# Part of the weight-residual splitting moved from a GpSimd subtract to a ScalarE negated copy plus an accumulating DMA

A Trainium2 kernel in raw Bass, reviewed for correctness before it was run.

## The reference

~~~python
import jax, jax.numpy as jnp
from jax import lax
import numpy as np
D_MODEL = 2048
BATCH = 1
SEQ = 256
DEPTH = 2
HEAD_DIM = 128
N_Q_HEADS = 8
N_KV_HEADS = 2
GQA_GROUP = N_Q_HEADS // N_KV_HEADS
N_MEM_HEADS = 4
MEM_TOKENS = 256
SGU_GROUPS = 4
SGU_CHUNK = 128
Q_BLOCK = 128
GRID_W = 64
ROPE_THETA = 10000.0
N_BRANCH = 3
EPS = 1e-6
D_FF = -(-8 * D_MODEL // (3 * 256)) * 256
SGU_WIDTH = SGU_GROUPS * HEAD_DIM
Q_WIDTH = N_Q_HEADS * HEAD_DIM
KV_WIDTH = N_KV_HEADS * HEAD_DIM
MEM_WIDTH = N_MEM_HEADS * HEAD_DIM
GATE_WIDTH = N_BRANCH * D_MODEL
IN_WIDTH = 2 * SGU_WIDTH + Q_WIDTH + 2 * KV_WIDTH + MEM_WIDTH + GATE_WIDTH
SPLIT_IDX = [2 * SGU_WIDTH,
             2 * SGU_WIDTH + Q_WIDTH,
             2 * SGU_WIDTH + Q_WIDTH + KV_WIDTH,
             2 * SGU_WIDTH + Q_WIDTH + 2 * KV_WIDTH,
             2 * SGU_WIDTH + Q_WIDTH + 2 * KV_WIDTH + MEM_WIDTH]
kernel_name = "hybrid_gated_sgu_gqa_memxattn_encoder"
def rms_norm(x, g):
    xf = x.astype(jnp.float32)
    y = xf * lax.rsqrt(jnp.mean(xf * xf, axis=-1, keepdims=True) + EPS)
    return (y * g.astype(jnp.float32)).astype(x.dtype)
def axial_rope_tables(rows):
    half = HEAD_DIM // 2
    inv = ROPE_THETA ** (-jnp.arange(0, half, 2, dtype=jnp.float32) / half)
    r = jnp.repeat(jnp.arange(rows, dtype=jnp.float32), GRID_W)
    c = jnp.tile(jnp.arange(GRID_W, dtype=jnp.float32), rows)
    ar = r[:, None] * inv[None, :]
    ac = c[:, None] * inv[None, :]
    return (jnp.cos(ar), jnp.sin(ar), jnp.cos(ac), jnp.sin(ac))
def rotate(x, cos, sin):
    x1, x2 = jnp.split(x, 2, axis=-1)
    cos = cos.astype(x.dtype)
    sin = sin.astype(x.dtype)
    return jnp.concatenate([x1 * cos - x2 * sin, x2 * cos + x1 * sin], axis=-1)
def apply_axial_rope(x, tabs):
    cos_r, sin_r, cos_c, sin_c = tabs
    half = HEAD_DIM // 2
    return jnp.concatenate([rotate(x[..., :half], cos_r, sin_r),
                            rotate(x[..., half:], cos_c, sin_c)], axis=-1)
def block_gqa(q, k, v):
    B, KV, G, S, Dh = q.shape
    nb = S // Q_BLOCK
    qb = q.reshape(B, KV, G, nb, Q_BLOCK, Dh).transpose(3, 0, 1, 2, 4, 5)
    scale = Dh ** -0.5
    def one_block(qblk):
        s = jnp.einsum('bkgqd,bksd->bkgqs', qblk, k).astype(jnp.float32) * scale
        p = jax.nn.softmax(s, axis=-1).astype(v.dtype)
        return jnp.einsum('bkgqs,bksd->bkgqd', p, v)
    o = lax.map(one_block, qb)
    return o.transpose(1, 2, 3, 0, 4, 5).reshape(B, KV, G, S, Dh)
def hybrid_layer(x, mem, tabs, norm_mix, w_in, gate_b, sgu_norm, sgu_w, sgu_b,
                 q_norm, k_norm, mem_norm, w_mem_kv, mq_norm, mk_norm,
                 w_br_sgu, w_br_attn, w_br_mem, w_out, norm_ffn, w_gate_up, w_down):
    B, S, D = x.shape
    M = mem.shape[1]
    h = rms_norm(x, norm_mix)
    z = h @ w_in
    z_sgu, zq, zk, zv, zmq, zg = jnp.split(z, SPLIT_IDX, axis=-1)
    zs = jax.nn.gelu(z_sgu, approximate=False)
    u, vs = jnp.split(zs, 2, axis=-1)
    vs = rms_norm(vs.reshape(B, S, SGU_GROUPS, HEAD_DIM), sgu_norm)
    vc = vs.reshape(B, S // SGU_CHUNK, SGU_CHUNK, SGU_GROUPS, HEAD_DIM)
    sp = jnp.einsum('gpq,bnqgc->bnpgc', sgu_w, vc) + sgu_b.T[None, None, :, :, None]
    y_sgu = u * sp.reshape(B, S, SGU_WIDTH)
    q = zq.reshape(B, S, N_Q_HEADS, HEAD_DIM).transpose(0, 2, 1, 3)
    k = zk.reshape(B, S, N_KV_HEADS, HEAD_DIM).transpose(0, 2, 1, 3)
    v = zv.reshape(B, S, N_KV_HEADS, HEAD_DIM).transpose(0, 2, 1, 3)
    q = apply_axial_rope(rms_norm(q, q_norm), tabs)
    k = apply_axial_rope(rms_norm(k, k_norm), tabs)
    o = block_gqa(q.reshape(B, N_KV_HEADS, GQA_GROUP, S, HEAD_DIM), k, v)
    y_attn = o.reshape(B, N_Q_HEADS, S, HEAD_DIM).transpose(0, 2, 1, 3).reshape(B, S, Q_WIDTH)
    mkv = rms_norm(mem, mem_norm) @ w_mem_kv
    mk, mv = jnp.split(mkv, 2, axis=-1)
    mk = rms_norm(mk.reshape(B, M, N_MEM_HEADS, HEAD_DIM), mk_norm).transpose(0, 2, 1, 3)
    mv = mv.reshape(B, M, N_MEM_HEADS, HEAD_DIM).transpose(0, 2, 1, 3)
    mq = rms_norm(zmq.reshape(B, S, N_MEM_HEADS, HEAD_DIM), mq_norm).transpose(0, 2, 1, 3)
    ms = jnp.einsum('bhqd,bhmd->bhqm', mq, mk).astype(jnp.float32) * (HEAD_DIM ** -0.5)
    mp = jax.nn.softmax(ms, axis=-1).astype(mv.dtype)
    mo = jnp.einsum('bhqm,bhmd->bhqd', mp, mv)
    y_mem = mo.transpose(0, 2, 1, 3).reshape(B, S, MEM_WIDTH)
    g = jax.nn.sigmoid((zg.reshape(B, S, N_BRANCH, D) + gate_b).astype(jnp.float32)).astype(x.dtype)
    y = (g[:, :, 0] * (y_sgu @ w_br_sgu)
         + g[:, :, 1] * (y_attn @ w_br_attn)
         + g[:, :, 2] * (y_mem @ w_br_mem))
    x = x + y @ w_out
    a, b = jnp.split(rms_norm(x, norm_ffn) @ w_gate_up, 2, axis=-1)
    return x + (jax.nn.silu(a) * b) @ w_down
def setup_inputs(seed: int = 0) -> dict:
    key = jax.random.key(seed)
    ks = jax.random.split(key, 24)
    f32 = jnp.float32
    def nrm(k, shape, fan_in):
        return jax.random.normal(k, shape, f32) * (fan_in ** -0.5)
    def gain(k, shape):
        return 1.0 + 0.05 * jax.random.normal(k, shape, f32)
    L = DEPTH
    return {
        "x": jax.random.normal(ks[0], (BATCH, SEQ, D_MODEL), f32),
        "mem": jax.random.normal(ks[1], (BATCH, MEM_TOKENS, D_MODEL), f32),
        "norm_mix": gain(ks[2], (L, D_MODEL)),
        "w_in": nrm(ks[3], (L, D_MODEL, IN_WIDTH), D_MODEL),
        "gate_b": 0.01 * jax.random.normal(ks[4], (L, N_BRANCH, D_MODEL), f32),
        "sgu_norm": gain(ks[5], (L, HEAD_DIM)),
        "sgu_w": nrm(ks[6], (L, SGU_GROUPS, SGU_CHUNK, SGU_CHUNK), SGU_CHUNK),
        "sgu_b": 1.0 + 0.05 * jax.random.normal(ks[7], (L, SGU_GROUPS, SGU_CHUNK), f32),
        "q_norm": gain(ks[8], (L, HEAD_DIM)),
        "k_norm": gain(ks[9], (L, HEAD_DIM)),
        "mem_norm": gain(ks[10], (L, D_MODEL)),
        "w_mem_kv": nrm(ks[11], (L, D_MODEL, 2 * MEM_WIDTH), D_MODEL),
        "mq_norm": gain(ks[12], (L, HEAD_DIM)),
        "mk_norm": gain(ks[13], (L, HEAD_DIM)),
        "w_br_sgu": nrm(ks[14], (L, SGU_WIDTH, D_MODEL), SGU_WIDTH),
        "w_br_attn": nrm(ks[15], (L, Q_WIDTH, D_MODEL), Q_WIDTH),
        "w_br_mem": nrm(ks[16], (L, MEM_WIDTH, D_MODEL), MEM_WIDTH),
        "w_out": nrm(ks[17], (L, D_MODEL, D_MODEL), D_MODEL),
        "norm_ffn": gain(ks[18], (L, D_MODEL)),
        "w_gate_up": nrm(ks[19], (L, D_MODEL, 2 * D_FF), D_MODEL),
        "w_down": nrm(ks[20], (L, D_FF, D_MODEL), D_FF),
    }
def reference(x, mem, norm_mix, w_in, gate_b, sgu_norm, sgu_w, sgu_b, q_norm, k_norm,
              mem_norm, w_mem_kv, mq_norm, mk_norm, w_br_sgu, w_br_attn, w_br_mem,
              w_out, norm_ffn, w_gate_up, w_down):
    rows = x.shape[1] // GRID_W
    tabs = axial_rope_tables(rows)
    for l in range(DEPTH):
        x = hybrid_layer(x, mem, tabs, norm_mix[l], w_in[l], gate_b[l], sgu_norm[l], sgu_w[l],
                         sgu_b[l], q_norm[l], k_norm[l], mem_norm[l], w_mem_kv[l], mq_norm[l],
                         mk_norm[l], w_br_sgu[l], w_br_attn[l], w_br_mem[l], w_out[l],
                         norm_ffn[l], w_gate_up[l], w_down[l])
    return x
_drawn_inputs = setup_inputs
def setup_inputs(seed=0):
    import zlib
    import numpy as np
    out = dict(_drawn_inputs(seed))
    spreads = {}
    factors = {'gate_b': 8.0,
     'q_norm': 8.0,
     'k_norm': 8.0,
     'mem_norm': 8.0,
     'mq_norm': 8.0,
     'mk_norm': 8.0}
    for name, (base, spread) in spreads.items():
        noise = np.random.default_rng([zlib.crc32(name.encode()), seed]).standard_normal(out[name].shape)
        drawn = base * np.exp(spread * noise) if base else spread * noise
        out[name] = __import__('jax').numpy.asarray(drawn.astype(out[name].dtype))
    for name, factor in factors.items():
        out[name] = (out[name] * factor).astype(out[name].dtype)
    return out
~~~

## The kernel before

This version passed the check below.

Parts that the change does not touch are left out, as marked.

~~~python
from contextlib import ExitStack
import numpy as np
import concourse.bass as bass
from concourse import mybir
F32 = mybir.dt.float32
F32R = mybir.dt.float32r
I32 = mybir.dt.int32
ALU = mybir.AluOpType
ACT = mybir.ActivationFunctionType
AX_X = mybir.AxisListType.X
P = 128
DEPTH = 2
D = 2048
SEQ = 256
TB = SEQ // P
HD = 128
N_Q, N_KV, N_MEM = 8, 2, 4
GROUP = N_Q // N_KV
N_HEADS = N_MEM + N_Q
SGU_G = 4
D_FF = 5632
N_BRANCH = 3
EPS = 1e-6
GRID_W = 64
ROPE_THETA = 10000.0
SCALE = float(HD) ** -0.5
COLS = 512
KT = D // P
UNIT_KT = 4
HALF_KT = 2
UNIT = UNIT_KT * COLS
HALF = HALF_KT * COLS
NC = D // COLS
FULL = KT // HALF_KT
RAW_SLOTS = 4
DMA_RING = 2048
SPLIT_SLOTS = 4
ACT_GROUPS = D_FF // COLS
PART = 4
LAST = ACT_GROUPS - 2 * PART
SQ = 32
QUADS = P // SQ
MEMROW_UNIT, XT_UNIT, X_UNIT = RAW_SLOTS + 2, RAW_SLOTS + 3, 3 * RAW_SLOTS
TR_Y0 = 6 + NC
U_AT, U_OUT = 18, 38
MEM_V_KT, KV_V_KT = 10, 14
PARTS = ((0, PART), (PART, PART), (2 * PART, LAST))
EARLY = NC - 1
X_ACC = (0, 1, 2, 0)
WARM_UP = 5
SEED = float(0x5F3759DF)
# ... lines 52 to 81 left out
N_UNITS = (2 * KT + 6 * KT + 3 * NC * KT + NC * (4 + 4 + 8) + NC * KT + 2 * ACT_GROUPS * KT
           + NC * D_FF // P) // UNIT_KT
MEM_UNIT = N_UNITS - 3 * NC * PART
FFN_ORDER = [("a", 0)]
# ... lines 86 to 89 left out
FFN_ACC = {name: (2, 0, 1)[i % 3] for i, name in enumerate(FFN_ORDER)}
LAST_ACC = FFN_ACC[len(PARTS) - 1, NC - 1]
V_MEM, V_MIX, V_FFN, V_MQ, V_MK, V_SGUB = 0, KT, 2 * KT, 3 * KT, 3 * KT + 1, 3 * KT + 2
N_VEC = V_SGUB + SGU_G
HEADS_AT = 8 * FULL
POOL_FROM, POOL_TO = HEADS_AT + (NC + 1 + 9) * FULL, HEADS_AT + (NC + 1 + 9 + 2 + NC) * FULL + 12
BIAS_FREE = [HEADS_AT + FULL * c + 4 for c in range(1, NC + 1)]
for c_ in range(NC - 1):
    BIAS_FREE += [HEADS_AT + FULL * (5 + 3 * c_) + 4, HEADS_AT + FULL * (5 + 3 * c_) + 11]
def on_pool(h):
    r = h % (2 * N_UNITS)
    return r % 4 == 0 and POOL_FROM <= r < POOL_TO
POOL_HALVES = [h for h in range(DEPTH * 2 * N_UNITS) if on_pool(h)]
def pool_before(h):
    return sum(1 for p_ in POOL_HALVES if p_ < h)
class Counts:
# ... lines 106 to 111 left out
def trunk(nc, weights, x_in, xT_in, mem_in, memT_in, vecs_in, gains_in, sguT_in, rope_in, bias_in, out):
    with ExitStack() as ctx:
        def sb(name, shape, dt=F32):
            return ctx.enter_context(nc.sbuf_tensor(name, shape, dt))
        def psum(name, shape):
            return ctx.enter_context(nc.psum_tensor(name, shape, F32))
        def sem(name):
            return ctx.enter_context(nc.semaphore(name))
        raw = sb("raw", [P, RAW_SLOTS, UNIT])
        w_hi = sb("w_hi", [P, SPLIT_SLOTS, HALF], F32R)
        w_lo = sb("w_lo", [P, SPLIT_SLOTS, HALF], F32R)
        a_hi = sb("a_hi", [P, KT, SEQ], F32R)
        a_lo = sb("a_lo", [P, KT, SEQ], F32R)
# ... lines 125 to 127 left out
        y = sb("y", [P, TB * D])
        rows = sb("rows", [P, 6, TB, COLS])
        mem_v = sb("mem_v", [P, TB, COLS])
        mem_kT = sb("mem_kT", [P, N_MEM, SEQ])
        mem_qT = sb("mem_qT", [P, N_MEM, SEQ])
        kT = sb("kT", [P, N_KV, SEQ])
        qT = sb("qT", [P, N_Q, SEQ])
        prob_b = sb("prob_b", [P, TB, SEQ])
        rope = sb("rope", [P, 2, TB, HD])
        turns = sb("turn", [P, 4, TB, HD])
        vecs_all = sb("vecs_all", [P, DEPTH, N_VEC])
        ident = sb("ident", [P, P])
        bias = sb("bias", [P, 2, COLS])
        stats = sb("stats", [P, 192])
        R_U, R_V, R_KV, R_MQ, R_Q = 0, 1, 2, 3, 4
        R_MK, R_TMP = R_Q, R_Q + 1
        y_rows = y[:, :].rearrange("p (t n) -> p t n", t=TB)
        xT = x[:, :, :].rearrange("p t d -> p (t d)").rearrange("p (k s) -> p k s", k=KT)
        memT = y[:, :].rearrange("p (k s) -> p k s", k=KT)
        mem_rows = rows[:, 0:4, :, :].rearrange("p a t n -> p (a t n)").rearrange("p (t n) -> p t n", t=TB)
        uT = rows[:, R_V, :, :].rearrange("p t n -> p (t n)").rearrange("p (k s) -> p k s", k=SGU_G)
        yT = [rows[:, r, :, :].rearrange("p t n -> p (t n)").rearrange("p (k s) -> p k s", k=4)
              for r in (R_MQ, R_KV, R_Q, R_TMP)]
        v_rows = rows[:, R_KV, :, N_KV * HD:COLS]
        sguT = qT[:, 0:2, :].rearrange("p a b -> p (a b)")
        gains = qT[:, 2:4, :].rearrange("p a b -> p (a b)")[:, 0:3 * HD]
        rs_mem, rs_x, rs_ffn = stats[:, 0:2], stats[:, 2:4], stats[:, 4:6]
        ss_mem, ss_x, ss_sum = stats[:, 6:8], stats[:, 8:10], stats[:, 10:12]
        ss_ffn = stats[:, 12:20].rearrange("p (t c) -> p t c", t=TB)
        ss, rs, newton, guess = stats[:, 20:28], stats[:, 28:36], stats[:, 140:164], stats[:, 164:188]
        kv_ss, q_ss = stats[:, 112:116], stats[:, 116:140]
        q_scale = stats[:, 52:76].rearrange("p (g t h) -> p g t h", g=3, t=TB)
        top = stats[:, 76:80].rearrange("p (b t) -> p b t", t=TB)
        low = stats[:, 80:84].rearrange("p (b t) -> p b t", t=TB)
        den = stats[:, 84:88].rearrange("p (b t) -> p b t", t=TB)
        inv = stats[:, 88:92].rearrange("p (b t) -> p b t", t=TB)
        roles = [((a_hi, a_lo), (b_hi, b_lo)), ((b_hi, b_lo), (a_hi, a_lo))]
        acc = [psum(f"acc{i}", [P, TB, COLS]) for i in range(3)]
        tr = psum("tr", [P, 4, SEQ])
        scores = acc[2]
        pT_ps = tr[:, 0:2, :]
        oT_ps = tr[:, 2:4, :]
        raw_loaded = [sem(f"raw_loaded{s}") for s in range(RAW_SLOTS)]
        hi_ready, lo_ready, half_used = sem("hi_ready"), sem("lo_ready"), sem("half_used")
        pool_lo = sem("pool_lo")
        taken = [sem(f"taken{i}") for i in range(3)]
        tr_done, tr_free = sem("tr_done"), sem("tr_free")
        op_hi = sem("op_hi")
        heads_turned, u_turned = sem("heads_turned"), sem("u_turned")
        mem_ready, head_ready = sem("mem_ready"), sem("head_ready")
        rows_ready = sem("rows_ready")
        sig_ready = sem("sig_ready")
        sgu_done, sums_done, rs_ready = sem("sgu_done"), sem("sums_done"), sem("rs_ready")
        mem_loaded = [sem(f"mem_loaded{s}") for s in range(FULL)]
        second_loaded = [sem(f"second_loaded{s}") for s in range(RAW_SLOTS)]
        quarter_loaded, first_hi, first_ready = sem("quarter_loaded"), sem("first_hi"), sem("first_ready")
        first_op = sem("first_op")
        tail_ready = sem("tail_ready")
        y_turned, y_ready = sem("y_turned"), sem("y_ready")
        xT_loaded, h_ready = sem("xT_loaded"), sem("h_ready")
        x_loaded, memrow_loaded = sem("x_loaded"), sem("memrow_loaded")
        vecs_loaded, rope_loaded, layer_loaded = sem("vecs_loaded"), sem("rope_loaded"), sem("layer_loaded")
        bias_loaded, bias_used = [sem("bias_loaded0"), sem("bias_loaded1")], sem("bias_used")
        ident_ready = sem("ident_ready")
        scored, low_ready, exp_done = sem("scored"), sem("low_ready"), sem("exp_done")
        inv_ready, prob_ready = sem("inv_ready"), sem("prob_ready")
        pT_done, pT_hi, pT_ready, oT_done = sem("pT_done"), sem("pT_hi"), sem("pT_ready"), sem("oT_done")
        v_hi_ready, v_ready, u_ready = sem("v_hi_ready"), sem("v_ready"), sem("u_ready")
        stored, x_final = sem("stored"), sem("x_final")
        load_step = sem("load_step")
        def prob(a):
            return rows[:, R_Q, :, 0:SEQ] if a % 2 == 0 else prob_b[:, :, :]
        def probT(m, a):
            return m[:, TB * (a % 2):TB * (a % 2) + TB, :]
        def value_kt(a):
            return MEM_V_KT + a if a < N_MEM else KV_V_KT + (a - N_MEM) // GROUP
        def by_token(m, kt0, heads):
            return m[:, kt0:kt0 + heads, :].rearrange("p h (t d) -> p t h d", t=TB)
        def by_value_head(v):
            return v.rearrange("p t (h d) -> p t h d", d=HD)
        def head_kt(a):
            return SGU_G + a
        def columns(c):
            return slice(c * COLS, (c + 1) * COLS) if isinstance(c, int) else bass.ds(c * COLS, COLS)
        def kts(j):
            return slice(4 * j, 4 * j + 4) if isinstance(j, int) else bass.ds(j * 4, 4)
        block = ctx.enter_context(nc.Block())
        @block.sync
        def _(sp):
            stream = weights.rearrange("l u p n -> (l u) p n")
            def load_memory(s):
                kt = slice(s * HALF_KT, (s + 1) * HALF_KT)
                sp.dma_start(memT[:, kt, :], memT_in[:, kt, :]).then_inc(mem_loaded[s], 16)
            def load_unit(u):
                s = u % RAW_SLOTS
                freed = 2 * (u - RAW_SLOTS) + 2
                sp.wait_ge(lo_ready, freed - pool_before(freed))
                if on_pool(freed - 2):
                    sp.wait_ge(pool_lo, pool_before(freed))
                sp.dma_start(raw[:, s, :], stream[u]).then_inc(raw_loaded[s], 16)
            sp.dma_start(raw[:, 0, 0:COLS], stream[0, :, 0:COLS]).then_inc(raw_loaded[0], 16)
            sp.dma_start(raw[:, 0, COLS:HALF], stream[0, :, COLS:HALF]).then_inc(quarter_loaded, 16)
            for s in range(RAW_SLOTS):
                if s > 0:
                    sp.dma_start(raw[:, s, 0:HALF], stream[s, :, 0:HALF]).then_inc(raw_loaded[s], 16)
                    load_memory(2 * s)
                sp.dma_start(raw[:, s, HALF:], stream[s, :, HALF:]).then_inc(second_loaded[s], 16)
                if s > 0:
                    load_memory(2 * s + 1)
            for u in range(RAW_SLOTS, DEPTH * N_UNITS):
                if u == MEMROW_UNIT:
                    sp.dma_start(mem_rows, mem_in.rearrange("b (t p) d -> p (b t) d", p=P)).then_inc(memrow_loaded, 16)
                if u == XT_UNIT:
                    sp.dma_start(xT, xT_in).then_inc(xT_loaded, 16)
                if u == X_UNIT:
                    sp.wait_ge(h_ready, NC)
                    sp.dma_start(x[:, :, :], x_in.rearrange("b (t p) d -> p (b t) d", p=P)).then_inc(x_loaded, 16)
                if u == MEM_UNIT:
                    sp.wait_ge(tr_done, TR_Y0)
                    for s in range(FULL):
                        load_memory(s)
                load_unit(u)
            out_rows = out.rearrange("b (t p) d -> p (b t) d", p=P)
            for c in range(NC - 1):
                sp.wait_ge(x_final, c + 1)
                sp.dma_start(out_rows[:, :, columns(c)], x[:, :, columns(c)]).then_inc(stored, 16)
            sp.wait_ge(x_final, NC)
            sp.dma_start(out_rows[:, 0, columns(NC - 1)], x[:, 0, columns(NC - 1)]).then_inc(stored, 16)
            sp.wait_ge(x_final, NC + 1)
            sp.dma_start(out_rows[:, 1, D - COLS:D - COLS // 2], x[:, 1, D - COLS:D - COLS // 2]).then_inc(stored, 16)
            sp.wait_ge(stored, 16 * (NC - 1 + TB + 1))
        @block.gpsimd
        def _(pool):
            n = Counts()
            pool.memset(prob_b[:, :, :], 0.0).then_inc(ident_ready, 1)
            pool.memset(ident[:, :], 0.0).then_inc(ident_ready, 1)
            pool.wait_ge(ident_ready, 2)
            pool.affine_select(out=ident[:, :], in_=ident[:, :], compare_op=ALU.not_equal, fill=1.0,
                               base=0, pattern=[[-1, P]], channel_multiplier=1).then_inc(ident_ready, 1)
            def load_bias(k, layer):
                pool.wait_ge(bias_used, n.at("bias", 1))
                pool.sem_inc(load_step, 1)
                pool.dma_start(bias[:, k % 2, :], bias_in[layer, k:k + 1, :].to_broadcast([P, COLS])
                               ).then_inc(bias_loaded[k % 2], 16)
                n.add("bias")
            def scale_head(a):
                pool.wait_ge(inv_ready, n.at("head", 1))
                pool.tensor_tensor(prob(a), prob(a), inv[:, a % 2, :].unsqueeze(2).to_broadcast([P, TB, SEQ]),
                                   ALU.mult).then_inc(prob_ready, 1)
                n.add("head")
            def split_to(position):
                while n.n.get("half", 0) < position:
                    h = n.n.get("half", 0)
                    if on_pool(h):
                        pool.wait_ge(hi_ready, h + 1)
                        pool.tensor_tensor(w_lo[:, h % SPLIT_SLOTS, :],
                                           raw[:, h // 2 % RAW_SLOTS, h % 2 * HALF:(h % 2 + 1) * HALF],
                                           w_hi[:, h % SPLIT_SLOTS, :].bitcast(F32), ALU.subtract
                                           ).then_inc(pool_lo, 1)
                    n.add("half")
            pool.wait_ge(half_used, FULL)
            pool.sem_inc(load_step, 1)
            pool.dma_start(rope[:, :, :, :], rope_in).then_inc(rope_loaded, 16)
            for layer in range(DEPTH):
                pool.wait_ge(scored, n.at("head", 1))
                pool.sem_inc(load_step, 1)
                pool.dma_start(sguT, sguT_in[layer]).then_inc(layer_loaded, 16)
                pool.dma_start(gains, gains_in[layer].to_broadcast([P, 3 * HD])).then_inc(layer_loaded, 16)
                load_bias(0, layer)
                load_bias(1, layer)
                at = layer * 2 * N_UNITS
                for a in range(N_HEADS):
                    split_to(at + HEADS_AT + 2 * a + 10)
                    scale_head(a)
                    if a in (3, 7, 11):
                        load_bias(2 + a // 4, layer)
                for k in range(5, N_BRANCH * NC):
                    split_to(at + BIAS_FREE[k - 2] + 1)
                    load_bias(k, layer)
                split_to(at + 2 * N_UNITS)
        @block.tensor
        def _(pe):
            n = Counts()
            def half(acc_i, hi, lo, kt, first, last):
                at = n.at("half")
                slot = at % SPLIT_SLOTS
                for k in range(HALF_KT):
                    if at == 0 and k == 0:
                        pe.wait_ge(first_op, 1)
                        pe.wait_ge(first_ready, 1)
                    elif k == 0 and on_pool(at):
                        pe.wait_ge(pool_lo, pool_before(at + 1))
                    elif k == 0 or at == 0:
                        pe.wait_ge(lo_ready, at + 1 - pool_before(at + 1))
                    if at == 0 and k == 1:
                        pe.wait_ge(mem_ready, 1)
                    wh = w_hi[:, slot, k * COLS:(k + 1) * COLS]
                    wl = w_lo[:, slot, k * COLS:(k + 1) * COLS]
                    for t in range(TB):
                        o = acc[acc_i][:, t, :]
                        tok = slice(t * P, (t + 1) * P)
                        pe.matmul(o, hi[:, kt + k, tok], wh, start=first and k == 0, stop=False)
                        pe.matmul(o, hi[:, kt + k, tok], wl, start=False, stop=False)
                        mm = pe.matmul(o, lo[:, kt + k, tok], wh, start=False, stop=last and k == HALF_KT - 1)
                mm.then_inc(half_used, 1)
                n.add("half")
            def last_pair(acc_i, hi, lo, kt):
                at = n.at("half")
                for t in range(TB):
                    o = acc[acc_i][:, t, :]
                    tok = slice(t * P, (t + 1) * P)
                    for h in range(2):
                        if t == 0:
                            pe.wait_ge(lo_ready, at + h + 1 - pool_before(at + h + 1))
                        for k in range(HALF_KT):
                            wh = w_hi[:, (at + h) % SPLIT_SLOTS, columns(k)]
                            wl = w_lo[:, (at + h) % SPLIT_SLOTS, columns(k)]
                            row = kt + h * HALF_KT + k
                            pe.matmul(o, hi[:, row, tok], wh, start=False, stop=False)
                            pe.matmul(o, hi[:, row, tok], wl, start=False, stop=False)
                            mm = pe.matmul(o, lo[:, row, tok], wh, start=False, stop=h == 1 and k == HALF_KT - 1)
                    if t == 0:
                        mm.then_inc(tail_ready, 1)
                mm.then_inc(half_used, 2)
                n.add("half", 2)
            def chunk(acc_i, hi, lo, halves=FULL, kt=0, first=0, upto=None, need=()):
                if first == 0:
                    pe.wait_ge(taken[acc_i], n.at(f"acc{acc_i}", 1))
                    n.add(f"acc{acc_i}")
                for h in range(first, halves if upto is None else upto):
                    if h in need:
                        pe.wait_ge(tr_free, n.at("tr", 1 - need[h]))
                    half(acc_i, hi, lo, kt + h * HALF_KT, h == 0, h == halves - 1)
            def transposes(src, blocks=4):
                pe.wait_ge(tr_free, n.at("tr", 1))
                for b in range(blocks):
# ... lines 364 to 422 left out
            for layer in range(DEPTH):
                A, B = roles[layer]
# ... lines 425 to 499 left out
                chunk(second, *A, first=2 * EARLY)
                for p, (j0, groups) in enumerate(PARTS):
                    for j in range(j0, j0 + groups):
                        if j > 0:
                            chunk(FFN_ACC["b", j], *A)
                        n.add("tr")
                        if j + 1 < ACT_GROUPS:
                            chunk(FFN_ACC["a", j + 1], *A)
                    acc_of = [FFN_ACC[p, c] for c in range(NC)]
                    if groups == PART:
                        chunk(acc_of[0], *B, need={0: 1, 6: 0})
                        for c in range(1, NC):
                            chunk(acc_of[c], *B)
                    else:
                        halves = 2 * groups
                        chunk(acc_of[0], *B, halves=halves, upto=halves - 2, need={0: 1})
                        chunk(acc_of[1], *B, halves=halves, upto=halves - 2)
                        chunk(acc_of[0], *B, halves=halves, first=halves - 2, need={halves - 2: 0})
                        chunk(acc_of[1], *B, halves=halves, first=halves - 2)
                        for c in range(2, NC):
                            if layer < DEPTH - 1 or c < NC - 1:
                                chunk(acc_of[c], *B, halves=halves)
                            else:
                                chunk(acc_of[c], *B, halves=halves, upto=halves - 2)
                                last_pair(acc_of[c], *B, (halves - 2) * HALF_KT)
        @block.scalar
        def _(act):
            n = Counts()
            act.dma_start(vecs_all[:, :, :], vecs_in).then_inc(vecs_loaded, 16)
            for s in range(2):
                kt = slice(s * HALF_KT, (s + 1) * HALF_KT)
                act.dma_start(memT[:, kt, :], memT_in[:, kt, :]).then_inc(mem_loaded[s], 16)
            def split(halves):
                for _ in range(halves):
                    h = n.n.get("half", 0)
                    slot, part = h // 2 % RAW_SLOTS, h % 2
                    if part == 0:
                        act.wait_ge(raw_loaded[slot], 16 * (h // (2 * RAW_SLOTS) + 1))
                    elif h < 2 * RAW_SLOTS:
                        act.wait_ge(second_loaded[slot], 16)
                    if h >= SPLIT_SLOTS:
                        act.wait_ge(half_used, h - SPLIT_SLOTS + 1)
                    act.activation(w_hi[:, h % SPLIT_SLOTS, :], raw[:, slot, part * HALF:(part + 1) * HALF],
                                   ACT.Copy).then_inc(hi_ready, 1)
                    n.add("half")
            def chunk_done(lead):
                act.wait_ge(half_used, n.at("half", -lead))
            def wait_tr():
                n.add("tr")
                act.wait_ge(tr_done, n.at("tr"))
            def op_gain(hi, kt0, gain):
                wait_tr()
                for k in range(kt0, kt0 + 4):
                    last = act.activation(hi[:, k, :], tr[:, k - kt0, :], ACT.Copy,
                                          scale=vecs_all[:, layer, gain + k:gain + k + 1])
                last.then_inc(op_hi, 1)
            def op_first(kt0):
                for k in range(kt0, kt0 + 4):
                    last = act.activation(a_hi[:, k, :], xT[:, k, :], ACT.Copy,
                                          scale=vecs_all[:, 0, V_MIX + k:V_MIX + k + 1])
                last.then_inc(op_hi, 1)
            def op_mem(of, s):
                act.wait_ge(mem_loaded[s], 16 * (of + 1))
                for kt in range(s * HALF_KT, (s + 1) * HALF_KT):
                    last = act.activation(roles[of][1][0][:, kt, :], memT[:, kt, :], ACT.Copy,
                                          scale=vecs_all[:, of, V_MEM + kt:V_MEM + kt + 1])
                last.then_inc(op_hi, 1)
            def op_plain(hi):
                wait_tr()
                act.activation(hi, tr[:, :, :], ACT.Copy).then_inc(op_hi, 1)
            def turn_out(dst, scale=1.0, blocks=4):
                wait_tr()
                act.activation(dst, tr[:, 0:blocks, :], ACT.Copy, scale=scale).then_inc(tr_free, 1)
            def take_out(acc_i, r, func, sums=None, spare=None):
                chunk_done(4)
                if sums is not None:
                    heads = sums.shape[1] // TB
                    for t in range(TB):
                        for g in range(heads):
                            act.activation(rows[:, spare, t, g * HD:(g + 1) * HD],
                                           acc[acc_i][:, t, g * HD:(g + 1) * HD], ACT.Square,
                                           scale=rs_x[:, t:t + 1], accum_out=sums[:, t * heads + g:t * heads + g + 1])
                for t in range(TB):
                    last = act.activation(rows[:, r, t, :], acc[acc_i][:, t, :], func, scale=rs_x[:, t:t + 1])
                last.then_inc(taken[acc_i], 1)
                n.add(f"acc{acc_i}")
            def wait_taken(acc_i):
                n.add(f"acc{acc_i}")
                act.wait_ge(taken[acc_i], n.at(f"acc{acc_i}", 1))
            def head_exp(a):
# ... lines 590 to 592 left out
                for t in range(TB):
                    last = act.activation(prob(a)[:, t, :], scores[:, a % 2, t * SEQ:(t + 1) * SEQ], ACT.Exp,
                                          bias=low[:, a % 2, t:t + 1],
                                          scale=q_scale[:, a // 4, t, a % 4:a % 4 + 1],
                                          accum_out=den[:, a % 2, t:t + 1])
                last.then_inc(exp_done, 1)
                n.add("head")
            def head_pT(a):
                act.wait_ge(pT_done, n.at("pT", 1))
                if a >= 2:
                    act.wait_ge(oT_done, n.at("pT", -1))
                act.activation(probT(m_hi, a), pT_ps, ACT.Copy).then_inc(pT_hi, 1)
                n.add("pT")
            def head_out(a):
                act.wait_ge(oT_done, n.at("oT", 1))
                act.activation(m_hi[:, head_kt(a), :], oT_ps[:, a % 2, :], ACT.Copy).then_inc(op_hi, 1)
                n.add("oT")
            def row_sums(src, t, out_):
                return act.activation(mem_rows[:, t, :], src[:, t, :], ACT.Square, accum_out=out_[:, t:t + 1])
            for layer in range(DEPTH):
                (h_hi, h_lo), (m_hi, m_lo) = roles[layer]
                if layer == 0:
                    act.wait_ge(ident_ready, 1)
                    act.activation(stats[:, 110:111], prob_b[:, 0, 0:1], ACT.Copy)
                    act.wait_ge(raw_loaded[0], 16)
                    act.activation(w_hi[:, 0, 0:COLS], raw[:, 0, 0:COLS], ACT.Copy).then_inc(first_hi, 1)
                    act.wait_ge(vecs_loaded, 16)
                    act.wait_ge(mem_loaded[0], 16)
                    for kt in range(HALF_KT):
                        act.activation(b_hi[:, kt, :], memT[:, kt, :], ACT.Copy,
                                       scale=vecs_all[:, 0, V_MEM + kt:V_MEM + kt + 1]).then_inc(op_hi, 1)
                    act.wait_ge(quarter_loaded, 16)
                    act.activation(w_hi[:, 0, COLS:HALF], raw[:, 0, COLS:HALF], ACT.Copy).then_inc(hi_ready, 1)
                    n.add("half")
                    for s in range(1, FULL):
# ... lines 628 to 675 left out
                take_out(1, R_V, ACT.Gelu)
                act.activation(by_token(m_hi, MEM_V_KT, N_MEM), by_value_head(mem_v[:, :, :]), ACT.Copy
                               ).then_inc(v_hi_ready, 1)
                split(4)
                split(4)
                take_out(0, R_KV, ACT.Copy, kv_ss, R_TMP)
                split(8)
                take_out(1, R_MQ, ACT.Copy, q_ss[:, 0:8], R_Q)
                split(8)
                take_out(0, R_Q, ACT.Copy, q_ss[:, 8:16], R_TMP)
                split(4)
                for s in range((NC + 1) * FULL):
                    split(1)
                    if s == 3:
                        take_out(1, R_Q + 1, ACT.Copy, q_ss[:, 16:24], R_V)
                    if s == 11:
                        act.activation(by_token(m_hi, KV_V_KT, N_KV), by_value_head(v_rows), ACT.Copy
                                       ).then_inc(v_hi_ready, 1)
                    if s % 2 == 0 and 0 <= (s - 8) // 2 < N_HEADS:
# ... lines 695 to 699 left out
                    if s == U_OUT:
                        act.wait_ge(u_turned, n.at("layer", 1))
                        act.activation(m_hi[:, 0:SGU_G, :], uT, ACT.Copy
                                       ).then_inc(op_hi, 1)
                n.add("acc0", NC // 2)
# ... lines 705 to 721 left out
                def op_y(c):
                    act.wait_ge(y_turned, NC * layer + c + 1)
                    act.activation(m_hi[:, 4 * c:4 * c + 4, :], yT[c], ACT.Copy).then_inc(op_hi, 1)
                split(2)
                op_y(0)
# ... lines 727 to 754 left out
                def sigmoid_inner(j, ahead=4, behind=4):
                    split(ahead)
                    chunk_done(4)
                    for t in range(TB):
                        last = act.activation(rows[:, R_U, t, :], acc[FFN_ACC["a", j]][:, t, :], ACT.Sigmoid,
                                              scale=rs_ffn[:, t:t + 1])
                    last.then_inc(sig_ready, 1)
                    split(behind)
# ... lines 763 to 791 left out
        def _(dve):
# ... lines 793 to 796 left out
            def split(halves):
                for _ in range(halves):
                    h = n.n.get("half", 0)
                    slot, part = h // 2 % RAW_SLOTS, h % 2
                    dve.wait_ge(hi_ready, n.at("half", 1))
                    if not on_pool(h):
                        dve.tensor_tensor(w_lo[:, h % SPLIT_SLOTS, :], raw[:, slot, part * HALF:(part + 1) * HALF],
                                          w_hi[:, h % SPLIT_SLOTS, :].bitcast(F32), ALU.subtract
                                          ).then_inc(lo_ready, 1)
                    n.add("half")
# ... lines 807 to 811 left out
            def op_gain(hi, lo, kt0, gain):
                wait_hi()
                for k in range(kt0, kt0 + 4):
                    last = dve.scalar_tensor_tensor(out=lo[:, k, :], in0=tr[:, k - kt0, :],
                                                    scalar=vecs_all[:, layer, gain + k:gain + k + 1],
                                                    in1=hi[:, k, :].bitcast(F32), op0=ALU.mult, op1=ALU.subtract)
                last.then_inc(tr_free, 1)
            def op_first(kt0):
                wait_hi()
                for k in range(kt0, kt0 + 4):
                    last = dve.scalar_tensor_tensor(out=a_lo[:, k, :], in0=xT[:, k, :],
                                                    scalar=vecs_all[:, 0, V_MIX + k:V_MIX + k + 1],
                                                    in1=a_hi[:, k, :].bitcast(F32), op0=ALU.mult, op1=ALU.subtract)
                last.then_inc(h_ready, 1)
            def op_mem(of, s):
                wait_hi()
                hi, lo = roles[of][1]
                for kt in range(s * HALF_KT, (s + 1) * HALF_KT):
                    last = dve.scalar_tensor_tensor(out=lo[:, kt, :], in0=memT[:, kt, :],
                                                    scalar=vecs_all[:, of, V_MEM + kt:V_MEM + kt + 1],
                                                    in1=hi[:, kt, :].bitcast(F32), op0=ALU.mult, op1=ALU.subtract)
                last.then_inc(mem_ready, 1)
            def rows_of(r):
# ... lines 835 to 854 left out
            def op_plain(kt):
                wait_hi()
                dve.tensor_tensor(m_lo[:, kt, :], tr[:, :, :], m_hi[:, kt, :].bitcast(F32), ALU.subtract
                                  ).then_inc(tr_free, 1)
            def rsqrt(out_, sums, width, times=None):
# ... lines 860 to 955 left out
            def head_lo(a):
                dve.wait_ge(pT_hi, n.at("pT", 1))
                dve.tensor_tensor(probT(m_lo, a), pT_ps, probT(m_hi, a).bitcast(F32), ALU.subtract
                                  ).then_inc(pT_ready, 1)
                n.add("pT")
            def values_lo(kt0, heads, src):
                n.add("v")
                dve.wait_ge(v_hi_ready, n.at("v"))
                dve.tensor_tensor(by_token(m_lo, kt0, heads), by_value_head(src),
                                  by_token(m_hi, kt0, heads).bitcast(F32), ALU.subtract).then_inc(v_ready, 1)
            def head_inv(a):
                dve.wait_ge(exp_done, n.at("inv", 1))
                dve.reciprocal(inv[:, a % 2, :], den[:, a % 2, :]).then_inc(inv_ready, 1)
                n.add("inv")
            def head_out(a):
                wait_hi()
                dve.tensor_tensor(m_lo[:, head_kt(a), :], oT_ps[:, a % 2, :], m_hi[:, head_kt(a), :].bitcast(F32),
                                  ALU.subtract).then_inc(head_ready, 1)
            def turn_tables():
                dve.wait_ge(rope_loaded, 16)
# ... lines 976 to 986 left out
            for layer in range(DEPTH):
                (h_hi, h_lo), (m_hi, m_lo) = roles[layer]
                if layer == 0:
                    dve.wait_ge(first_hi, 1)
                    dve.tensor_tensor(w_lo[:, 0, 0:COLS], raw[:, 0, 0:COLS], w_hi[:, 0, 0:COLS].bitcast(F32),
                                      ALU.subtract).then_inc(first_ready, 1)
                    dve.wait_ge(vecs_loaded, 16)
                    for kt, done in ((0, first_op), (1, mem_ready)):
                        wait_hi()
                        dve.scalar_tensor_tensor(out=b_lo[:, kt, :], in0=memT[:, kt, :],
                                                 scalar=vecs_all[:, 0, V_MEM + kt:V_MEM + kt + 1],
                                                 in1=b_hi[:, kt, :].bitcast(F32), op0=ALU.mult,
                                                 op1=ALU.subtract).then_inc(done, 1)
                    dve.wait_ge(hi_ready, 1)
                    dve.tensor_tensor(w_lo[:, 0, COLS:HALF], raw[:, 0, COLS:HALF], w_hi[:, 0, COLS:HALF].bitcast(F32),
                                      ALU.subtract).then_inc(lo_ready, 1)
                    n.add("half")
                    for s in range(1, FULL):
# ... lines 1005 to 1136 left out
                for s in range((NC + 1) * FULL):
# ... lines 1138 to 1159 left out
                    if s == U_OUT + 1:
                        wait_hi()
                        dve.tensor_tensor(m_lo[:, 0:SGU_G, :], uT, m_hi[:, 0:SGU_G, :].bitcast(F32), ALU.subtract
                                          ).then_inc(u_ready, 1)
                    if s >= FULL + 3 and s % FULL == 3:
# ... lines 1165 to 1183 left out
                def op_y(c):
                    wait_hi()
                    dve.tensor_tensor(m_lo[:, 4 * c:4 * c + 4, :], yT[c], m_hi[:, 4 * c:4 * c + 4, :].bitcast(F32),
                                      ALU.subtract).then_inc(y_ready, 1)
                def gates(c):
                    yc = y_rows[:, :, columns(c)]
# ... lines 1190 to 1334 left out
def kernel(x, mem, norm_mix, w_in, gate_b, sgu_norm, sgu_w, sgu_b, q_norm, k_norm, mem_norm, w_mem_kv,
# ... lines 1336 to 1354 left out
    arrays = {
        "weights": stream,
        "x_in": np.asarray(x),
        "xT_in": np.asarray(x)[0].T.reshape(KT, P, SEQ).transpose(1, 0, 2),
# ... lines 1359 to 1369 left out
    args = [nc.dram_tensor(name, a.shape, F32, kind="ExternalInput").ap() for name, a in arrays.items()]
    out = nc.dram_tensor("out", tuple(np.shape(x)), F32, kind="ExternalOutput").ap()
# ... lines 1372 to 1375 left out
~~~

## The change

For the weight halves picked by `on_pool`, the low part `raw - w_hi` no longer runs as a GpSimd elementwise subtract. ScalarE writes the negated rounded weight into `w_lo`, and a DMA issued from GpSimd then adds the original weights straight from DRAM, which leaves the same residual. GpSimd only issues the transfer, so its slow two-input subtract disappears. The `raw` slot can also be refilled as soon as ScalarE and VectorE have read it.

~~~diff
--- before.py
+++ after.py
@@ -168,9 +168,9 @@
         pT_ps = tr[:, 0:2, :]
         oT_ps = tr[:, 2:4, :]
         raw_loaded = [sem(f"raw_loaded{s}") for s in range(RAW_SLOTS)]
         hi_ready, lo_ready, half_used = sem("hi_ready"), sem("lo_ready"), sem("half_used")
-        pool_lo = sem("pool_lo")
+        neg_ready, pool_lo = sem("neg_ready"), sem("pool_lo")
         taken = [sem(f"taken{i}") for i in range(3)]
         tr_done, tr_free = sem("tr_done"), sem("tr_free")
         op_hi = sem("op_hi")
         heads_turned, u_turned = sem("heads_turned"), sem("u_turned")
@@ -222,9 +222,9 @@
                 s = u % RAW_SLOTS
                 freed = 2 * (u - RAW_SLOTS) + 2
                 sp.wait_ge(lo_ready, freed - pool_before(freed))
                 if on_pool(freed - 2):
-                    sp.wait_ge(pool_lo, pool_before(freed))
+                    sp.wait_ge(neg_ready, pool_before(freed))
                 sp.dma_start(raw[:, s, :], stream[u]).then_inc(raw_loaded[s], 16)
             sp.dma_start(raw[:, 0, 0:COLS], stream[0, :, 0:COLS]).then_inc(raw_loaded[0], 16)
             sp.dma_start(raw[:, 0, COLS:HALF], stream[0, :, COLS:HALF]).then_inc(quarter_loaded, 16)
             for s in range(RAW_SLOTS):
@@ -258,8 +258,9 @@
             sp.wait_ge(stored, 16 * (NC - 1 + TB + 1))
         @block.gpsimd
         def _(pool):
             n = Counts()
+            weight_rows = weights.rearrange("l u p n -> (l u) p n")
             pool.memset(prob_b[:, :, :], 0.0).then_inc(ident_ready, 1)
             pool.memset(ident[:, :], 0.0).then_inc(ident_ready, 1)
             pool.wait_ge(ident_ready, 2)
             pool.affine_select(out=ident[:, :], in_=ident[:, :], compare_op=ALU.not_equal, fill=1.0,
@@ -278,13 +279,12 @@
             def split_to(position):
                 while n.n.get("half", 0) < position:
                     h = n.n.get("half", 0)
                     if on_pool(h):
-                        pool.wait_ge(hi_ready, h + 1)
-                        pool.tensor_tensor(w_lo[:, h % SPLIT_SLOTS, :],
-                                           raw[:, h // 2 % RAW_SLOTS, h % 2 * HALF:(h % 2 + 1) * HALF],
-                                           w_hi[:, h % SPLIT_SLOTS, :].bitcast(F32), ALU.subtract
-                                           ).then_inc(pool_lo, 1)
+                        pool.wait_ge(neg_ready, pool_before(h + 1))
+                        pool.dma_start(w_lo[:, h % SPLIT_SLOTS, :],
+                                       weight_rows[h // 2, :, h % 2 * HALF:(h % 2 + 1) * HALF],
+                                       accum_op=ALU.add).then_inc(pool_lo, 16)
                     n.add("half")
             pool.wait_ge(half_used, FULL)
             pool.sem_inc(load_step, 1)
             pool.dma_start(rope[:, :, :, :], rope_in).then_inc(rope_loaded, 16)
@@ -315,9 +315,9 @@
                     if at == 0 and k == 0:
                         pe.wait_ge(first_op, 1)
                         pe.wait_ge(first_ready, 1)
                     elif k == 0 and on_pool(at):
-                        pe.wait_ge(pool_lo, pool_before(at + 1))
+                        pe.wait_ge(pool_lo, 16 * pool_before(at + 1))
                     elif k == 0 or at == 0:
                         pe.wait_ge(lo_ready, at + 1 - pool_before(at + 1))
                     if at == 0 and k == 1:
                         pe.wait_ge(mem_ready, 1)
@@ -540,8 +540,11 @@
                     if h >= SPLIT_SLOTS:
                         act.wait_ge(half_used, h - SPLIT_SLOTS + 1)
                     act.activation(w_hi[:, h % SPLIT_SLOTS, :], raw[:, slot, part * HALF:(part + 1) * HALF],
                                    ACT.Copy).then_inc(hi_ready, 1)
+                    if on_pool(h):
+                        act.activation(w_lo[:, h % SPLIT_SLOTS, :], raw[:, slot, part * HALF:(part + 1) * HALF],
+                                       ACT.Copy, scale=-1.0).then_inc(neg_ready, 1)
                     n.add("half")
             def chunk_done(lead):
                 act.wait_ge(half_used, n.at("half", -lead))
             def wait_tr():
~~~

## The check

The check is the build for the chip, then a run in the instruction-level simulator with its race detector on. The run must end, and the outputs must be finite and agree with the reference within bounds. The ways it can end:

A. it passes
B. a data race: two accesses to the same memory (SBUF, PSUM or DRAM) that nothing orders, a PSUM bank conflict among them
C. a semaphore race: a wait that different increments can meet, or an increment or clear that is not ordered with a wait and can change what the wait sees
D. deadlock or hang: instructions wait on each other for ever, whether the build finds the cycle, the simulator stops, or the run times out
E. NaN or inf turns up in an output or on the way
F. wrong values: finite, but they differ from the reference by more than the check allows
G. a read of memory that was never written or still holds another tile's data, or an access out of bounds
H. the build refuses the kernel: no space, an operand or instruction that the hardware rules do not allow, or a check of the builder such as low-precision accumulation
I. the chip stops the program with an error

## The review, before the run

**Which halves.** `FULL` is 8 and `HEADS_AT` is 64, so `POOL_FROM` is 176 and `POOL_TO` is 236. With `r % 4 == 0` that gives 15 halves per layer, 30 in all. `N_UNITS` is 976 / 4 = 244, so `2 * N_UNITS` is 488, a multiple of four. Every selected half therefore uses split slot 0 and is the first half of its unit.

**`w_lo` slot 0.**
- The writers are ScalarE's negated copy and then the DMA. The reader is TensorE.
- The negated copy follows `act.wait_ge(half_used, h - SPLIT_SLOTS + 1)`, so TensorE has finished half h-4 in that slot.
- The DMA follows `pool.wait_ge(neg_ready, pool_before(h + 1))`, which counts this half's copy.
- TensorE waits `16 * pool_before(at + 1)`, which counts this half's transfer.
- The next VectorE write to the slot waits on `hi_ready`, behind ScalarE's `half_used` wait. That closes the ring.

**`w_hi`.** TensorE no longer reaches `hi_ready` through the GpSimd subtract. The chain is now the ScalarE hi copy, the next ScalarE instruction, `neg_ready`, the DMA, then `pool_lo`. It relies on in-order ScalarE completion, as the existing loops that signal only on `last` do. It also relies on the DMA carrying its issuer's order.

**`raw`.** GpSimd no longer reads it; the DMA reads DRAM. SP waits `neg_ready >= pool_before(freed)`, which includes half `freed - 2`, so both ScalarE reads of the first half are over. `lo_ready >= freed - pool_before(freed)` covers VectorE's second half, and through `hi_ready` ScalarE's read of it. Safe.

**`pool_lo` as a shared DMA semaphore.** The Trainium skill's "DMA: Bandwidth & Descriptors" warns that two transfers in flight on one semaphore can satisfy a wait early. Here the negated copy for h+4 needs `half_used >= h + 1`. TensorE gives that only after it has passed the wait for half h, so at most one of these transfers is in flight. The final count is 30 × 16 = 480. All uses shown were rescaled: SP moved to `neg_ready`, and TensorE multiplies by 16.

**`neg_ready`.** Only ScalarE increments it, by one, in order. No race.

**Deadlock.** The new ScalarE instruction adds no wait. GpSimd waits at the same program point as before, one ScalarE instruction later, and does not block on the transfer. SP's wait is weaker than before. No new cycle appears.

**Addresses.** `weight_rows[h // 2, :, h % 2 * HALF:...]` matches SP's `stream[u]` and the old `raw` slice. Both sides are [128, 1024].

**Numerics.** A copy with `scale=-1.0` rounds symmetrically, so the slot holds `-w_hi`. Adding the fp32 weight leaves the same small residual as before, which fits the narrower format. Slot 0 is written before the accumulate reads it, so there is no uninitialised read.

**Operand rules: least trust.** The destination is `F32R` and the source is F32, so this transfer both accumulates and casts. The same skill page allows each on GpSimd's software path and says that a float32r destination always casts. It does not say that the two combine. A builder dtype check on accumulation, or a rule about who may produce a float32r matmul operand, would refuse it. Keeping the destination typed `F32R` is at least the form in which the matmul operand is declared.

**Two lesser doubts.**
- The other GpSimd transfers that follow a wait put `pool.sem_inc(load_step, 1)` between wait and transfer, and the new one does not. Nothing waits on `load_step` in the code shown, and the wait still precedes the issue.
- `DMA_RING = 2048` may size the descriptor scratch. At 16 bytes each that would be 128 descriptors per partition, against far fewer per engine here for its eight 4 KiB rows. With one of these in flight beside a few small loads, it fits.

Chances: A 0.63, B 0.05, C 0.03, D 0.06, E 0.01, F 0.04, G 0.01, H 0.15, I 0.02.

Forecast: A

## The result

The version passed the check. It also gave the right result on a Trainium2 chip.

## Which parts matter

Each of these was run through the same check:

- the change without its part at lines 226 to 226 (from `sp.wait_ge(pool_lo, pool_before(freed))`) of the kernel before: failed with a semaphore race ("SemaphoreRace: SP (I-249) waits for semaphore $108 pool_lo >= 1, which can be met part-way through Pool (I-1165) (incremented it to 16): on hardware the wait may pass before all of it has landed.")
- the change without its part at lines 282 to 286 (from `pool.wait_ge(hi_ready, h + 1)`) of the kernel before: failed with a data race ("RaceCondition: Single-core race (core 0) / WRITE(w_lo) without proper synchronization with prior op WRITE(w_lo) which is Activation instruction #320, but this WRITE is only synchronized with Activation instructions through #319. / Prior Instruction I-15299 : ACT Activation out=[dt.float32r@w_lo_set:[[4096, 128], [1, 1024]]] in=[dt.float32@raw_set:[[8192, 128], [1, 1024]], 0, -1, 0] func=ActivationFunctionType.Copy  update:S[neg_ready]++1")

## Why

The change keeps three orderings intact: `-w_hi` lands before the addition, the addition lands before the matmul, and nothing reuses `raw` or `w_lo` early.

**Negated copy before the addition.** ScalarE writes `w_hi`, signals `hi_ready`, then writes `w_lo` and signals `neg_ready`. GpSimd issues the transfer after `pool.wait_ge(neg_ready, pool_before(h + 1))`, a count that includes this half's copy. The run with the old GpSimd part restored, its subtract included, tests this place. That part waits on `hi_ready, h + 1`, one ScalarE instruction too early, and the detector reported two writes of `w_lo`, the later "only synchronized with Activation instructions through #319" while the earlier was #320. The message also shows that the detector takes a signal on a ScalarE compute instruction to cover that engine's earlier compute instructions, so `neg_ready` covers the `w_hi` copy as well.

**Addition before the matmul.** The transfer adds 16 to `pool_lo`, and TensorE waits for `16 * pool_before(at + 1)`. The first selected half is 176, so the first value is 16; 15 halves per layer and two layers end at 480. An unscaled wait here was not run, but the run with SP's old wait shows its kind: `pool_lo >= 1` against an increment of 16 is a semaphore race.

**One semaphore, one transfer in flight.** All selected halves use split slot 0, because `r % 4 == 0` and a layer has 488 halves. The ScalarE copies for half h+4 follow `half_used >= h + 1`. TensorE signals that only after passing its wait for half h's full 16. Partial counts of two transfers therefore cannot mix. Selecting neighbouring halves in different slots would lose this protection (not run).

**Reuse of `w_lo` slot 0.** The same `half_used` wait puts both ScalarE writes after TensorE's last read of the slot. A later VectorE write waits for `hi_ready`, which lies behind that wait too.

**Refill of `raw`.** The addend now comes from DRAM (`weight_rows`), so the slot's only readers are ScalarE and VectorE. SP waits for `lo_ready` and for `neg_ready, pool_before(freed)`. With `freed` equal to 178 the `lo_ready` value is 177, which is VectorE's increment for half 177. That increment follows `hi_ready >= 178`, and ScalarE signals 178 after the negated copy of half 176. By this count the `neg_ready` wait repeats an order that `lo_ready` already gives; removing it altogether was not run. What the left-out run shows is that the old `pool_lo` wait cannot stay, not that SP would otherwise overwrite live data.

**Addresses and values.** `weight_rows[h // 2, :, h % 2 * HALF:(h % 2 + 1) * HALF]` is the DRAM source of the `raw` half that ScalarE rounds. The check and the chip run confirm the values.

**Operand rule.** The transfer adds F32 data into an `F32R` tile. The build and the simulator accepted it, and the chip gave the right result. The evidence does not show how the sum is rounded on the way in, whether other dtype pairs would be accepted, or whether the change is faster.

## On a chip

The chip run gave the right result, so acceptance of the accumulating, casting transfer is not left to the simulator alone. What stays open is timing: the Trainium skill's "DMA: Bandwidth & Descriptors" says that an accumulate reads its destination and writes it later with nothing holding the bytes between, so safety rests on the `neg_ready` and full-count `pool_lo` waits in the code, and one right run does not measure any margin. No speed figure is shown.

## The review in hindsight

The forecast was right. A main step was the count of transfers in flight on `pool_lo`, which no run tested by itself: "the negated copy for h+4 needs `half_used >= h + 1`", tied to TensorE's wait for the full 16. With the traces of `w_lo`, `w_hi`, `raw` and `neg_ready`, that spoke against both race letters, and the two left-out runs failed at waits the review had followed.

The place it trusted least, accumulation into an `F32R` tile from F32, turned out to be accepted. Nothing in the printed code could have closed that doubt, so leaving weight on H was fair.

One small gap: in the `raw` paragraph the review gives the first half to `neg_ready` and the second half to `lo_ready`. It notes that `lo_ready` reaches back through `hi_ready`, but stops at ScalarE's read of the second half. One step further back in ScalarE's order lies the negated copy of the first half, so by this count `lo_ready` alone already orders the refill (not run). This does not alter the verdict.

The numerics line says that the residual "fits the narrower format" without working it out. What supports it is that the earlier subtract wrote the same residual into the same `F32R` tile, and that the check and the chip run gave right values.

## What to carry to other kernels

When a compute instruction that signals by 1 becomes a DMA that signals by 16, find every wait on that semaphore and either scale it or move it; one old wait left behind was reported as a semaphore race. When a buffer gains an extra compute writer, the next writer on another engine must be ordered after that writer has finished, for example by its own signal or by one on a later compute instruction of its engine; here a signal from the instruction just before it left two unordered writes. Before letting several DMAs share a semaphore, count how many can be in flight, and find the wait that keeps the number at one, or wait only for the total, as the final wait on `stored` does.
